# A change to a kernel

A Trainium2 kernel in Tile. Each change is traced through the code before it is run; then its result is given, and at the end why.

## The inputs

From the reference program:

~~~python
D_MODEL = 1024
BATCH = 1
SEQ = 256
DEPTH = 1
CHUNK = 64
EPS = 1e-6
GLA_HEADS = 4
GLA_DK = 128
GLA_DV = 128
GLA_LOWRANK = 16
GLA_TAU = 16.0
GLA_QK = GLA_HEADS * GLA_DK
GLA_V = GLA_HEADS * GLA_DV
SGU_GROUPS = 4
SGU_GROUP_DIM = 128
SGU_BLOCK = 128
SGU_W = SGU_GROUPS * SGU_GROUP_DIM
PEER_HEADS = 8
PEER_DKEY = 256
PEER_NKEYS = 128
PEER_TOPK = 16
PEER_EXPERTS = PEER_NKEYS * PEER_NKEYS
PEER_TOKEN_BLOCK = 128
IN_COLS = (GLA_QK, GLA_QK, GLA_V, GLA_V, GLA_LOWRANK, SGU_W, SGU_W, D_MODEL, D_MODEL)
IN_WIDTH = sum(IN_COLS)
GRID_W = 64
CTX_LEN = 256
RET_HEADS = 4
RET_DK = 256
RET_DV = 512
RET_CHUNK = 128
FOURIER_GROUPS = 4
FOURIER_DG = 256
D_FF = 2816
ROPE_BASE = 10000.0
N_MOD = 9
RET_QK = RET_HEADS * RET_DK
RET_V = RET_HEADS * RET_DV
FOURIER_W = FOURIER_GROUPS * FOURIER_DG
IN_COLS_2 = 2 * RET_QK + 2 * RET_V + FOURIER_W + 2 * D_MODEL
_drawn_inputs = setup_inputs
def setup_inputs(seed=0):
    out = dict(first_inputs(seed))
    for name, value in second_inputs(seed + 1).items():
        if name != "x":
            out[name + "_2"] = value
    return out
def setup_inputs(seed=0):
    import zlib
    import numpy as np
    out = dict(_drawn_inputs(seed))
    spreads = {}
    factors = {'gla_norm_g': 3.865,
     'sgu_ln_g': 6.014,
     'sgu_ln_b': 6.093,
     'sgu_b': 3.85,
     'final_g': 2.771,
     'c_ctx_2': 3.789,
     'b_ada_2': 3.154,
     'norm_ffn1_2': 8.0,
     'norm_mix_2': 8.0,
     'ret_gn_w_2': 25.823,
     'norm_ffn2_2': 31.095,
     'norm_final_2': 8.103}
    for name, (base, spread) in spreads.items():
        noise = np.random.default_rng([zlib.crc32(name.encode()), seed]).standard_normal(out[name].shape)
        drawn = base * np.exp(spread * noise) if base else spread * noise
        out[name] = __import__('jax').numpy.asarray(drawn.astype(out[name].dtype))
    for name, factor in factors.items():
        out[name] = (out[name] * factor).astype(out[name].dtype)
    return out
~~~

## The kernel

This version passes the check below. Parts that the changes do not touch are left out, as marked.

~~~python
from contextlib import ExitStack
import numpy as np
import concourse.bacc as _bacc
import concourse.bass as bass
import concourse.tile as _tile
from concourse import mybir
from concourse._compat import with_exitstack
from concourse.bass_utils import run_bass_kernel_spmd as _run
F32 = mybir.dt.float32
F32R = mybir.dt.float32r
F16 = mybir.dt.float16
U16 = mybir.dt.uint16
AF = mybir.ActivationFunctionType
ALU = mybir.AluOpType
AX = mybir.AxisListType
PSUM = bass.MemoryType.PSUM
P = 128
T = 256
D = 1024
KD = D // P
EPS = 1e-6
NEG = -3.0e38
NFF = 22
GSCALE = 16384.0
RAW = 3
EARLY = 4
GF = 20
VEC = [("norm1_g", 8), ("gla_norm_g", 4), ("norm2_g", 8), ("final_g", 8), ("b_ada_2", 72),
       ("norm_ffn1_2", 8), ("norm_mix_2", 8), ("ret_gn_w_2", 16), ("norm_ffn2_2", 8),
       ("norm_final_2", 8)]
VOFF = {}
_o = 0
for _n, _w in VEC:
    VOFF[_n] = _o
# ... lines 35 to 41 stand in the diff
        self.ahead_raw, self.ahead_split = ahead_raw, ahead_split
        self.row, self.ahead_row, self.row_end = None, 0, 0
        self.late, self.soon = [], []
    def later(self, fn, n=0):
        self.late.append([n, fn])
    def now(self):
        fs, self.soon = self.soon, []
        for f in fs:
            f()
    def settle(self):
        now = [f for n, f in self.late if n <= 0]
        self.late = [[n - 1, f] for n, f in self.late if n > 0]
        for f in now:
            f()
    def rows(self, pool, ahead, end):
        self.row, self.ahead_row, self.row_end = pool, ahead, end
    def run(self, items, begin=None):
        nc = self.nc
        units = [a for it in items if it[0] == "w" for a in (it[1] if isinstance(it[1], list) else [it[1]])]
        rows = [it[1] for it in items if it[0] == "r"]
        raws, splits, rowt = {}, {}, {}
        nd = ns = up = nr = ur = 0
        def fetch():
            nonlocal nd, ns, nr
            while nd < len(units) and nd < up + self.ahead_raw:
                raws[nd] = self.raw.tile([P, 1024], F32, name="raw", tag="raw")
                nc.sync.dma_start(out=raws[nd], in_=units[nd])
                nd += 1
            while nr < min(self.row_end, ur + self.ahead_row):
                rowt[nr] = self.row.tile([P, 1024], F32, name="row", tag="row", bufs=self.ahead_row)
                nc.gpsimd.dma_start(out=rowt[nr], in_=rows[nr])
                nr += 1
            while ns < len(units) and ns < min(up + self.ahead_split, nd):
                r = raws.pop(ns)
                hi = self.split.tile([P, 1024], F32R, name="whi", tag="whi")
                lo = self.split.tile([P, 1024], F32R, name="wlo", tag="wlo")
                nc.scalar.copy(hi, r)
                nc.vector.tensor_tensor(out=lo, in0=r, in1=hi, op=ALU.subtract)
                splits[ns] = (hi, lo)
                ns += 1
        if begin is not None:
            begin(fetch)
        for kind, ap, fn in items:
            fetch()
            if kind == "e":
                fn()
            elif kind == "r":
                fn(rowt.pop(ur))
                ur += 1
            elif isinstance(ap, list):
                fn([splits.pop(up + n) for n in range(len(ap))])
                up += len(ap)
                self.now()
                fetch()
                self.settle()
            else:
                fn(*splits.pop(up))
                up += 1
                self.now()
                fetch()
                self.settle()
        while self.late:
            self.settle()
class Halves:
    def __init__(self, t):
        self.t = t
    def __getitem__(self, key):
        p, d, t = key
        if isinstance(d, slice):
            n = d.start // 4
            return self.t[n][p, d.start - 4 * n:d.stop - 4 * n, t]
        return self.t[d // 4][p, d % 4, t]
def merge(main, fill, first=0, every=1.0):
    out, k, acc = [], 0, 0.0
    n = 0
    for it in main:
        out.append(it)
        if it[0] == "e":
            continue
        n += 1
# ... lines 122 to 124 left out
        while acc >= 1.0 and k < len(fill):
            out.append(fill[k])
# ... lines 127 to 129 left out
def spread_by(a, b):
    total = sum(c for c, _ in b)
    out, j, done = [], 0, 0.0
    for i, it in enumerate(a):
# ... lines 134 to 137 left out
        out.append(it)
# ... lines 139 to 141 left out
def spread(a, b):
    out, j = [], 0
    for i, it in enumerate(a):
# ... lines 145 to 148 left out
        out.append(it)
    return out
@with_exitstack
def body(ctx, tc, I, out):
# ... lines 153 to 161 left out
    em = Emit(nc, rawp, splp, RAW, 3)
# ... lines 163 to 180 left out
    state = Sx.enter_context(tc.tile_pool(name="state", bufs=1))
# ... lines 182 to 192 left out
    def scr(wk, shape=(P, 512)):
        return wk.tile(list(shape), F32, name="scr", tag="scr", bufs=NSCR[wk.name])
    def norm_sq(x, wk):
        def squares():
            for j in range(4):
                q = scr(wk)
# ... lines 199 to 201 left out
    def ones_sum(qs, bank=bankB):
        ps = bank()
        for j, q in enumerate(qs):
            for a in range(2):
                pe.matmul(ps[:, :T], ones, q[:, a * T:a * T + T], start=j + a == 0, stop=a == 1 and j == len(qs) - 1)
        return ps
    def qsum(qs):
        for a, b in ((0, 1), (2, 3), (0, 2)):
            dve.tensor_tensor(out=qs[a], in0=qs[a], in1=qs[b], op=ALU.add)
    def rstd_of(ps, n, width, wk):
        r = scr(wk)[:, :width]
        act.activation(out=r, in_=ps[:, :width], func=AF.Sqrt, bias=eps[:, 0:1], scale=1.0 / n)
        r2 = scr(wk)[:, :width]
        dve.reciprocal(out=r2, in_=r)
        return r2
    def apply_norm(x, r, gain, hi, lo, wk, shift=None, ks=range(KD)):
        late = []
        def low(k, n):
            if shift is None:
                dve.tensor_tensor(out=lo[:, k, :], in0=n, in1=hi[:, k, :], op=ALU.subtract)
            else:
                dve.scalar_tensor_tensor(out=lo[:, k, :], in0=n, scalar=shift[:, k:k + 1], in1=hi[:, k, :],
                                         op0=ALU.add, op1=ALU.subtract)
        for k in ks:
            n = wk.tile([P, T], F32, name="nn", tag="nn", bufs=2 if wk.name == "pb" else 3)
            dve.scalar_tensor_tensor(out=n, in0=x[:, k, :], scalar=gain[:, k:k + 1], in1=r,
                                     op0=ALU.mult, op1=ALU.mult)
            if shift is None:
                act.copy(hi[:, k, :], n)
            else:
                act.activation(out=hi[:, k, :], in_=n, func=AF.Identity, bias=shift[:, k:k + 1])
            late.append((k, n))
# ... lines 234 to 236 left out
    def parts(x, gain, y, wk, ready=None, pairs=range(4)):
        qs = []
        def his():
            for p in pairs:
                for d in (2 * p + 1, 2 * p):
                    if ready is not None:
                        ready(d)
                    act.activation(out=y[0][:, d, 0:T], in_=x[:, d, :], func=AF.Identity, scale=gain[:, d:d + 1])
        def lows():
            for p in pairs:
                for d in (2 * p + 1, 2 * p):
                    dve.scalar_tensor_tensor(out=y[1][:, d, 0:T], in0=x[:, d, :], scalar=gain[:, d:d + 1],
                                             in1=y[0][:, d, 0:T], op0=ALU.mult, op1=ALU.subtract)
        def squares():
            for p in pairs:
                qs.append(scr(wk))
                act.activation(out=qs[-1], in_=x[:, 2 * p:2 * p + 2, :].rearrange("p a t -> p (a t)"), func=AF.Square)
        return his, lows, squares, qs
    def parts_of(x, gain, y, wk, ready, then=None):
        his, lows, squares, qs = parts(x, gain, y, wk, ready)
# ... lines 257 to 261 left out
        return qs
# ... lines 263 to 272 left out
    def shift_parts(c0, y):
        sh = modx[:, c0:c0 + 8].unsqueeze(2).to_broadcast([P, KD, 2])
        act.copy(y[0][:, :, T:T + 2], sh)
        dve.tensor_tensor(out=y[1][:, :, T:T + 2], in0=sh, in1=y[0][:, :, T:T + 2], op=ALU.subtract)
    def root(ps, wk, scale=1.0 / D, bias=None):
# ... lines 278 to 280 left out
    def before(aps, y, keep, key, bank, width=T + 2):
# ... lines 282 to 303 left out
    def normed(x, gain, hi, lo, wk, shift=None):
        apply_norm(x, rstd_of(norm_sq(x, wk), D, T, wk), gain, hi, lo, wk, shift)
# ... lines 306 to 312 left out
    def split(src, hi, lo):
        act.copy(hi, src)
        dve.tensor_tensor(out=lo, in0=src, in1=hi, op=ALU.subtract)
    def split_half(src, hi, lo):
        act.activation(out=hi, in_=src, func=AF.Copy, scale=0.5)
        dve.scalar_tensor_tensor(out=lo, in0=src, scalar=0.5, in1=hi, op0=ALU.mult, op1=ALU.subtract)
# ... lines 319 to 338 left out
    def tm(aps, xs, evac, bank):
        box = {}
        items = []
        for u in range(4):
# ... lines 343 to 360 left out
            items.append(("w", aps[u], fn))
# ... lines 362 to 374 left out
    def ffn(w13, w2, x, wk, done, pre, rest=None):
        acc = Acc()
        hold = {}
        items = []
        W = T if rest is None else T + 2
        def gate(j):
# ... lines 381 to 386 left out
            else:
                ca, cb = shifted(pa_, w), shifted(pb_, w)
                u = E_["p"].tile([P, T], F32, name="nn", tag="nn", bufs=3)
# ... lines 390 to 395 left out
            def low():
                hold["m", j] = apair()
                split(s, *hold["m", j])
            if rest is None:
                em.later(low)
            elif j < 2:
                silu()
                em.soon += [prod, low]
# ... lines 404 to 440 left out
        def down(j):
            def fn(hi, lo):
# ... lines 443 to 445 left out
                if f is not None and j + 2 == NFF - 1:
                    em.soon.append(f)
# ... lines 448 to 455 left out
        items.append(("w", [w13[0], w13[NFF]], up0))
        if rest is not None:
            items.append(("e", None, begun))
        for j in range(1, NFF):
            items.append(("w", w13[NFF + j], up(j, 1)))
            items.append(("w", w13[j], up(j, 0)))
            if rest is None and j < NFF - 1:
                items.append(("w", w2[j - 1], down(j - 1)))
            elif rest is not None and 2 < j < NFF - 1:
                for n in (0, 1) if j == 3 else (j - 2,):
                    items.append(("w", w2[n], down(n)))
# ... lines 467 to 469 left out
        else:
            items.append(("w", w2[NFF - 3], down(NFF - 3)))
        items.append(("w", w2[NFF - 2], down(NFF - 2)))
        items.append(("w", w2[NFF - 1], down(NFF - 1)))
        return items
    hT = {}
    S = {}
    A = ExitStack()
    pa = A.enter_context(tc.tile_pool(name="pa", bufs=1))
# ... lines 479 to 521 left out
    for n in ("k1", "k2"):
        kT.append(state.tile([P, P], F32, name=n))
# ... lines 524 to 526 left out
    def begin(fetch):
        S["q"] = []
        for n, pairs in enumerate(([0, 1], [2], [3])):
            his, lows, squares, qs = parts(x0, V("norm1_g"), Y1(), pa, pairs=pairs)
# ... lines 531 to 533 left out
            S["q"] += qs
# ... lines 535 to 566 left out
    def ev_tm(dst):
        def f(i, t, ps):
            act.copy(dst[:, t, :], ps)
        return f
    def ev_alr(ps):
        act.copy(az[0:16, :], ps[0:16, :T])
# ... lines 573 to 582 left out
    def decay_logs():
        dve.tensor_scalar(out=lg, in0=dr, scalar1=0.0, scalar2=None, op0=ALU.min)
        dve.scalar_tensor_tensor(out=dr, in0=lg, scalar=2.0, in1=dr, op0=ALU.mult, op1=ALU.subtract)
        return dr
    def gla_z():
# ... lines 588 to 590 left out
        def exps():
            m, a = [], []
            for t in range(2):
                m.append(scr(pa))
                dve.tensor_scalar(out=m[t], in0=b[t], scalar1=0.0, scalar2=None, op0=ALU.min)
                a.append(scr(pa))
                dve.scalar_tensor_tensor(out=a[t], in0=m[t], scalar=2.0, in1=b[t], op0=ALU.mult, op1=ALU.subtract)
# ... lines 598 to 600 left out
        def lns(m, a):
# ... lines 602 to 604 left out
            dve.tensor_tensor(out=lg, in0=lg, in1=dr, op=ALU.subtract)
            for t in range(2):
                dve.tensor_tensor(out=m[t], in0=m[t], in1=a[t], op=ALU.subtract)
                dve.tensor_scalar(out=la[:, t, :], in0=m[t], scalar1=1.0 / 16.0, scalar2=None, op0=ALU.mult)
        em.later(exps)
    def gla_k(t):
        def f():
            ps = bankB()
            pe.matmul(ps, maskL, la[:, t, :], start=True, stop=True)
            def g():
                e = scr(pa)
# ... lines 616 to 620 left out
        ps = bankB()
# ... lines 622 to 626 left out
    def gla_kv(c):
        def f():
# ... lines 629 to 634 left out
            def g():
                if c == 0:
                    act.copy(st.rearrange("p h v -> p (h v)"), ps)
# ... lines 638 to 645 left out
    def gla_o(p):
        def f():
# ... lines 648 to 654 left out
            sq = scr(pa)
            def g():
                act.copy(o.rearrange("p a t -> p (a t)"), ps)
# ... lines 658 to 661 left out
    def gla_n():
# ... lines 663 to 665 left out
        def g():
            for p in range(2):
                r = scr(pa)
# ... lines 669 to 676 left out
    def gla_y(p):
        def f():
# ... lines 679 to 685 left out
            split(o, ya[0][:, 2 * p:2 * p + 2, :], ya[1][:, 2 * p:2 * p + 2, :])
        return ("e", None, f)
    vn = pa.tile([P, 2, 512], F32, name="vn")
    def sgu_st():
# ... lines 690 to 695 left out
        for t in range(2):
            sd = pa.tile([P, 2], F32, name="bsd", tag="bsd", bufs=2)
            act.activation(out=sd[:, 0:1], in_=S["mv", t][:, 1:2], func=AF.Sqrt, bias=eps[:, 0:1])
            S["sd", t] = sd
    def sgu_ln(t):
        def f():
            mv, sd = S["mv", t], S["sd", t]
            dve.reciprocal(out=sd[:, 1:2], in_=sd[:, 0:1])
            n = scr(pa)
            dve.scalar_tensor_tensor(out=mv[:, 1:2], in0=mv[:, 0:1], scalar=-1.0, in1=sd[:, 1:2],
                                     op0=ALU.mult, op1=ALU.mult)
            act.activation(out=n, in_=gsv[:, t, :], func=AF.Identity, scale=sd[:, 1:2], bias=mv[:, 1:2])
# ... lines 708 to 710 left out
    def sgu_mix(p):
        def f():
            ps = bankB()
            for gg in range(2):
                g = 2 * p + gg
                for b in range(2):
                    c0 = gg * T + b * P
                    pe.matmul(ps[:, c0:c0 + P], vn[:, b, g * P:g * P + P], wsT[:, g, :], start=True, stop=True)
            def h():
                m = scr(pa, (P, 2, 2, P))
# ... lines 721 to 725 left out
                em.later(lambda: split(y, yb[0][:, 2 * p:2 * p + 2, :], yb[1][:, 2 * p:2 * p + 2, :]))
# ... lines 727 to 755 left out
    def branch(u, y, is_b):
        def fn(hi, lo):
# ... lines 758 to 765 left out
            def g():
# ... lines 767 to 769 left out
                else:
                    t = scr(pa, (P, 2, T))
# ... lines 772 to 809 left out
    items = merge(main, [ada(j, (1,)) for j in range(32)], first=4, every=0.66)
# ... lines 811 to 819 left out
    def open_b():
# ... lines 821 to 823 left out
        pb = Bx.enter_context(tc.tile_pool(name="pb", bufs=1))
# ... lines 825 to 828 left out
        for s_ in range(2):
            for t in range(2):
                B["s", s_, t] = pb.tile([P, 8, P], F32, name=f"s{s_}{t}", tag=f"s{s_}{t}", bufs=1)
                B["v", s_, t] = pb.tile([P, 8, 16], F32, name=f"v{s_}{t}")
                B["i", s_, t] = pb.tile([P, 8, 16], U16, name=f"i{s_}{t}")
# ... lines 834 to 836 left out
    def ctx_norm(name, c0):
        st = {}
        def a():
            pb, x = B["p"], B["ctx"]
            g = pb.tile([P, KD], F32, name="gc", tag="gc", bufs=2)
            dve.scalar_tensor_tensor(out=g, in0=modc[:, c0 + 8:c0 + 16], scalar=1.0, in1=V(name),
# ... lines 843 to 845 left out
            st["g"], st["q"] = g, [q2[:, 0, :], q2[:, 1, :], scr(pb), scr(pb)]
            for j, q in enumerate(st["q"]):
                act.activation(out=q, in_=x[:, 2 * j:2 * j + 2, :].rearrange("p a t -> p (a t)"), func=AF.Square)
        def b():
            st["r"] = rstd_of(ones_sum(st["q"]), D, T, B["p"])
        def c(k0, k1):
            apply_norm(B["ctx"], st["r"], st["g"], B["n"][0], B["n"][1], B["p"], shift=modc[:, c0:c0 + 8],
                       ks=range(k0, k1))
        return [a, b, lambda: c(0, 3), lambda: c(3, 6), lambda: c(6, 8)]
    def ev_qc(j):
        def f(ps):
            q = B["p"].tile([P, T], F32, name="qc", tag="qc", bufs=3)
            act.copy(q, ps[:, :T])
            B["qc", j] = q
        return f
    def score(j):
        def f():
# ... lines 863 to 866 left out
            def g():
                for t in range(2):
                    act.copy(B["s", j % 2, t][:, j // 2, :], ps[:, t * P:t * P + P])
# ... lines 870 to 883 left out
    def topk(t, h):
        def f():
            top16([(B["s", s_, t][:, h, :], B["v", s_, t][:, h, :], B["i", s_, t][:, h, :]) for s_ in range(2)], P)
        return ("e", None, f)
    SEG = [(0, 1, 16, 0), (1, 3, 8, 16), (4, 4, 4, 40), (8, 8, 1, 56)]
    def cand(t):
        def f():
            c = B["p"].tile([P, 8, 64], F32, name="cand", tag="cand", bufs=1)
            for a0, na, nb, c0 in SEG:
                dve.tensor_tensor(
                    out=c[:, :, c0:c0 + na * nb].rearrange("p h (a b) -> p h a b", a=na),
# ... lines 895 to 902 left out
    def pick(t, s_):
        def a():
# ... lines 905 to 908 left out
            dve.tensor_copy(key, B["i", s_, t])
            if s_ == 0:
# ... lines 911 to 913 left out
                dve.tensor_tensor(out=st[:, :, 1:16], in0=key[:, :, 1:16], in1=key[:, :, 0:15], op=ALU.subtract)
# ... lines 915 to 925 left out
        def b():
            pos, key = B["eq"]
            eq = B["p"].tile([P, P, 16], F16, name="peq", tag="peq", bufs=1)
            dve.tensor_tensor(out=eq, in0=pos.unsqueeze(2).to_broadcast([P, P, 16]),
                              in1=(starts if s_ == 0 else iota[:, 0:16, 0]).unsqueeze(1).to_broadcast([P, P, 16]),
                              op=ALU.is_ge if s_ == 0 else ALU.is_equal)
# ... lines 932 to 936 left out
        def d():
            eq, key = B["eq"]
            B["x", s_, t] = B["p"].tile([P, P], F32, name=f"x{s_}", tag=f"x{s_}", bufs=1)
            dve.tensor_reduce(out=B["x", s_, t], in_=eq, axis=AX.X, op=ALU.add)
        return [(0.6, [("e", None, a)])] + [(2.2, [("e", None, f)]) for f in (b, c, d)]
    def gates(t):
        def a():
# ... lines 944 to 947 left out
            dve.tensor_tensor(out=e, in0=v, in1=v[:, :, 0:1].to_broadcast([P, 8, 16]), op=ALU.subtract)
            act.activation(out=e, in_=e, func=AF.Exp)
            B["e"] = e
        def b():
# ... lines 952 to 964 left out
            dve.tensor_tensor(out=l32, in0=e2, in1=h32, op=ALU.subtract)
# ... lines 966 to 1010 left out
    def gbuilds(half, groups):
        out_, late = [], None
        for g in groups:
            a, b = gbuild(half, g)
            out_.append([a] + ([late] if late else []))
# ... lines 1016 to 1038 left out
    def ev_kc(c):
        def f(ps):
            t = B["p"].tile([P, T], F32, name="qc", tag="qc", bufs=3)
            act.copy(t, ps[:, :T])
            act.dma_start(out=kD[:, c, :], in_=t)
        return f
    def ev_vc(h):
        def f(i, t, ps):
            v = scr(B["p"])
# ... lines 1048 to 1072 left out
    items.append(fm2(I["wq"][4:6], X2, [ev_qc(4), ev_qc(5)]))
    for j in range(6, 16):
        if j < 8:
            items += [score(2 * j - 12), score(2 * j - 11)]
        items.append(fm(I["wq"][j], X2, ev_qc(j)))
        items.append(score(j - 2))
        if j % 2 == 0 and j > 6:
            items.append(topk(0, j // 2 - 4))
# ... lines 1081 to 1098 left out
    cu.append(fm2(I["wqk"][8:10], XC, [ev_kc(0), ev_kc(1)]))
# ... lines 1100 to 1119 left out
        em.rows(Cx.enter_context(tc.tile_pool(name="prow", bufs=1)), 2, 112)
# ... lines 1121 to 1136 left out
    def ready(b, a):
        ah, al = apair()
        split(a, ah, al)
# ... lines 1140 to 1155 left out
    E_ = {}
    Ex = ExitStack()
    def open_pd():
# ... lines 1159 to 1161 left out
        pd = Ex.enter_context(tc.tile_pool(name="pd", bufs=1))
# ... lines 1163 to 1187 left out
    def rest_c():
        pd, x, h1, qs, fg = E_["p"], E_["x"], E_["h1"], E_["q"], V("final_g")
        ps = bankA()
        for k in range(KD):
            pe.matmul(ps[:, :T], E_["w"][:, k, :], qs[k // 2][:, (k % 2) * T:(k % 2) * T + T], start=k == 0,
# ... lines 1193 to 1196 left out
        def add(a, b):
            dve.tensor_tensor(out=qs[a], in0=qs[a], in1=qs[b], op=ALU.add)
        def sum_x():
            s1 = ones_sum(qs[:1])
            E_["r1"] = scr(pd)[:, :T]
            act.activation(out=E_["r1"], in_=s1[:, :T], func=AF.Sqrt, bias=eps[:, 0:1], scale=1.0 / D)
# ... lines 1203 to 1212 left out
    def late_norm(x, c0, n0):
        def f(d):
# ... lines 1215 to 1217 left out
            n, sh = scr(E_["p"])[:, :T], modx[:, c0 + d:c0 + d + 1]
# ... lines 1219 to 1221 left out
            em.later(lambda: dve.scalar_tensor_tensor(out=lo[:, d, :], in0=n, scalar=sh, in1=hi[:, d, :],
                                                      op0=ALU.add, op1=ALU.subtract), 1)
# ... lines 1224 to 1231 left out
    after = {1: 0, 61: 31}
# ... lines 1233 to 1252 left out
    def gain_of(pl, name, c0):
        g = pl.tile([P, KD], F32, name="gain", tag="gain", bufs=3)
        dve.scalar_tensor_tensor(out=g, in0=modx[:, c0:c0 + 8], scalar=1.0, in1=V(name), op0=ALU.add, op1=ALU.mult)
        return g
    def half_gate(c0, factor):
        hg = E_["p"].tile([P, KD], F32, name="hg", tag="hg", bufs=2)
        dve.tensor_scalar(out=hg, in0=modx[:, c0:c0 + 8], scalar1=factor, scalar2=None, op0=ALU.mult)
# ... lines 1260 to 1266 left out
    def x_prep(name, c0, g0, factor, y):
        E_["hg"] = half_gate(g0, factor)
        E_["g"] = gain_of(E_["p"], name, c0 + 8)
        E_["y"] = y()
        shift_parts(c0, E_["y"])
# ... lines 1272 to 1281 left out
    M = {}
    Mx, Kx, Ax = ExitStack(), ExitStack(), ExitStack()
    def open_d():
# ... lines 1285 to 1288 left out
        M["f"] = pm.tile([P, 2, D], F32, name="ftm")
        M["y"] = [(pm.tile([P, 4, T], F32R, name=f"yh{n}"), pm.tile([P, 4, T], F32R, name=f"yl{n}")) for n in range(2)]
        pk = Kx.enter_context(tc.tile_pool(name="pk", bufs=1))
# ... lines 1292 to 1295 left out
        M["D"] = pk.tile([P, 4, 2, 384], F32, name="D")
        M["rope"] = pk.tile([P, 2, T], F32, name="rope")
        pool.dma_start(out=M["rope"], in_=I["tab"][:, 0:2 * T].rearrange("p (a t) -> p a t", a=2))
# ... lines 1299 to 1305 left out
        E_["fp"] = E_["fx"].enter_context(tc.tile_pool(name="pf", bufs=1))
    def f1_done(acc):
        x_parts(acc)
    def open_r():
        E_["fx"].close()
        M["r"] = Ax.enter_context(tc.tile_pool(name="pr", bufs=1))
    def ev_gate(name, j):
        def f(ps):
# ... lines 1314 to 1316 left out
            u = pd.tile([P, T], F32, name="nn", tag="nn", bufs=3)
# ... lines 1318 to 1329 left out
    def dist_x():
        pf = E_["fp"]
        w = pf.tile([P, 2, 384], F32, name="dw", tag="dw", bufs=1)
        k = pf.tile([P, 2, 384], F32, name="dk", tag="dk", bufs=1)
# ... lines 1334 to 1349 left out
    def decay_x(h):
        powers([M["D"][:, h, n, :] for n in range(2)], h)
    def decay_x2(h):
        e = M["D"][:, h, :, :]
        dve.tensor_tensor(out=e, in0=e, in1=M["dk"], op=ALU.mult)
        dve.tensor_tensor(out=e[:, 0, :], in0=e[:, 0, :], in1=e[:, 1, :], op=ALU.add)
    def decay_c(h):
        if h % 2 == 0:
            M["de"] = E_["fp"].tile([P, 2, 384], F32, name="de", tag="dk" if h else "dx", bufs=1)
        e = M["D"][:, h, 1, :], M["de"][:, h % 2, :]
        powers(e, h)
        em.later(lambda: dve.tensor_tensor(out=e[0], in0=e[0], in1=e[1], op=ALU.add), 1)
    def qk(h, which):
        def rot(ps):
            M["ps"] = ps
        def rot2(ps1):
# ... lines 1366 to 1368 left out
            t = [scr(pd, (P, 2, T)) for _ in range(2)]
# ... lines 1370 to 1372 left out
            dve.tensor_tensor(out=dst[:, 2 * h, :], in0=t[0][:, 0, :], in1=t[1][:, 1, :], op=ALU.subtract)
# ... lines 1374 to 1385 left out
            if j == 3:
                table(AF.Sqrt)
        return fm(I["wg"][4 * h + j], XN, ev)
    def att_s(h):
        def f():
            sc = M["r"].tile([P, 4, T], F32, name="sc", tag="sc", bufs=1)
            for p in range(2):
                ps = bankB()
                src = M["kx"] if p == 0 else M["kc"]
                for t in range(2):
                    for eo in range(2):
                        c = 2 * h + eo
                        pe.matmul(ps[:, t * T:t * T + T], src[:, c, t * P:t * P + P], M["qx"][:, c, :],
                                  start=eo == 0, stop=eo == 1)
                for t in (1, 0):
                    m0 = P * (1 - t)
                    dve.tensor_tensor(out=sc[:, 2 * p + t, :], in0=ps[:, t * T:t * T + T],
                                      in1=M["D"][:, h, p, m0:m0 + T], op=ALU.mult)
            M["sc", h] = sc
        return ("e", None, f)
    def att_o(h):
        def f():
            sc = M.pop(("sc", h))
            pd = E_["p"]
            s = None
            ns = []
            for p in range(2):
                ps = bankB()
                for cc in range(2):
                    c = 2 * p + cc
                    for jt in range(4):
                        pe.matmul(ps[:, cc * T:cc * T + T], M["vx" if jt < 2 else "vc"][:, jt % 2, h, c * P:c * P + P], sc[:, jt, :],
                                  start=jt == 0, stop=jt == 3)
                q = scr(pd)
                act.activation(out=q, in_=ps, func=AF.Square)
                n = M["r"].tile([P, 2, T], F32, name="on", tag="on", bufs=2)
                for cc in range(2):
                    c = 2 * p + cc
                    dve.scalar_tensor_tensor(out=n[:, cc, :], in0=ps[:, cc * T:cc * T + T],
                                             scalar=V("ret_gn_w_2")[:, 4 * h + c:4 * h + c + 1],
                                             in1=E_["h1"][:, 4 * (h % 2) + c, :], op0=ALU.mult, op1=ALU.mult)
                ns.append(n)
                if s is None:
                    s = q
                else:
                    dve.tensor_tensor(out=q, in0=s, in1=q, op=ALU.add)
                    s = q
            M["o", h] = (ns, s)
        return ("e", None, f)
    def att_n(h):
        def f():
            ns, s = M.pop(("o", h))
            pd = E_["p"]
            p2 = bankB()
            pe.matmul(p2[:, :T], ones, s[:, :T], start=True, stop=False)
            pe.matmul(p2[:, :T], ones, s[:, T:], start=False, stop=True)
            r = rstd_of(p2, 512, T, pd)
            yh, yl = M["y"][h % 2]
            for p in range(2):
                n = ns[p]
                dve.tensor_tensor(out=n, in0=n, in1=r.unsqueeze(1).to_broadcast([P, 2, T]), op=ALU.mult)
                split(n, yh[:, 2 * p:2 * p + 2, :], yl[:, 2 * p:2 * p + 2, :])
        return ("e", None, f)
    accr = Acc()
    def pret(h, c):
        def fn(hi, lo):
            yh, yl = M["y"][h % 2]
            k = 4 * h + c
            accr.step(hi, lo, yh[:, c, :], yl[:, c, :], k == 0, k == 15)
            if k == 15:
                for d in ORDER:
                    dve.scalar_tensor_tensor(out=M["sga"][:, d, :], in0=M["sga"][:, d, :], scalar=1.0,
                                             in1=accr.o(d), op0=ALU.add, op1=ALU.mult)
        return fn
    def ev_f(g):
        def f(i, t, ps):
            act.copy(M["f"][:, t, g * 512:g * 512 + 512], ps)
        return f
    def open_four():
        Ax.close()
# ... lines 1466 to 1475 stand in the diff
        def f():
# ... lines 1477 to 1500 stand in the diff
            t = scr(E_["p"])[:, :T]
            dve.scalar_tensor_tensor(out=t, in0=M["sgf"][:, j, :], scalar=1.0, in1=ps[:, :T],
                                     op0=ALU.add, op1=ALU.mult)
            dve.tensor_tensor(out=t, in0=t, in1=M["sga"][:, j, :], op=ALU.add)
            em.later(lambda: split_half(t, M["m"][0][:, j, :], M["m"][1][:, j, :]))
        return f
    accm = Acc()
    def mixout(k):
        def fn(hi, lo):
            if k == 1:
                x_prep("norm_ffn2_2", 48, 40, 1.0, lambda: npair(npool, "n", T + 2))
            accm.step(hi, lo, M["m"][0][:, k, :], M["m"][1][:, k, :], k == 0, k == KD - 1)
            if k == KD - 1:
                x_parts(accm)
        return fn
    def open_f2():
        Kx.close()
        Mx.close()
# ... lines 1519 to 1527 stand in the diff
        r = rstd_of(norm_sq(x, pd), D, T, pd)
        for d in range(KD):
            o = pd.tile([P, T], F32, name="nn", tag="nn", bufs=3)
            dve.scalar_tensor_tensor(out=o, in0=x[:, d, :], scalar=V("norm_final_2")[:, d:d + 1], in1=r,
                                     op0=ALU.mult, op1=ALU.mult)
            nc.sync.dma_start(out=out[:, d, :], in_=o)
    YN = lambda: E_["y"]
    f1 = ffn(I["f13a"], I["f2a"], YN, lambda: E_["fp"], f1_done, "x", rest_c)
    f1[-2:-2] = [("e", None, lambda: x_prep("norm_mix_2", 24, 16, 0.5, lambda: ypair(M["k"], "vx")))]
    items += f1
    YB = lambda: E_["y"]
    def mix_first():
        x_rest(AF.Exp)
        for j in range(2):
            em.later(lambda j=j: ev_gate("sga", j)(M["b", 0, j]))
        late_norm(E_["x"], 24, 3)
        em.later(dist_x, 1)
        for h in range(4):
            em.later(lambda h=h: decay_x(h), 3 + 2 * h)
            em.later(lambda h=h: decay_x2(h), 15 + 2 * h)
        em.later(dist_c, 16)
        for h in range(4):
            em.later(lambda h=h: decay_c(h), 20 + 2 * h)
    items += [before(I["wga"][0:2], lambda: E_["y"], M, 0, bankB), ("e", None, mix_first)]
    items += [unit_y(I["wga"][j], ev_gate("sga", j)) for j in range(2, 8)]
    items += [unit_y(I["wgf"][j], ev_gate("sgf", j)) for j in range(8)]
    for h in range(4):
        items += tm(I["wv"][4 * h:4 * h + 4], [XN], ev_v(h), bankA)
    items.append(("e", None, open_r))
    for h in range(4):
        items += qk(h, 1)
    items.append(("e", None, lambda: em.later(lambda: dve.tensor_scalar(
        out=M["rope"], in0=M["rope"], scalar1=1.0 / 16.0, scalar2=None, op0=ALU.mult), 0)))
    for h in range(4):
        items += qk(h, 0)
    for g in range(2):
        items += tm(I["wf"][4 * g:4 * g + 4], [XN], ev_f(g), bankA)
    gu = [[gunit(h, j) for j in range(4)] for h in range(4)]
    pr = [[("w", I["pr"][4 * h + c], pret(h, c)) for c in range(4)] for h in range(4)]
# ... lines 1567 to 1576 stand in the diff
    items += ffn(I["f13b"], I["f2b"], YN, lambda: E_["fp"], f2_done, "x", x_rest)
    em.run(items, begin)
    E_["fx"].close()
    Ex.close()
def _cols(w):
    c = w.shape[1] // P
    return w.reshape(KD, P, c, P).transpose(2, 1, 0, 3).reshape(c, P, 1024)
def _moving(w):
    c = w.shape[1] // 512
    return w.reshape(4, 2, P, c, 512).transpose(3, 0, 2, 1, 4).reshape(c * 4, P, 1024)
def _fmv(v):
    return v.reshape(-1, P).T
def _tables():
    f = np.float32
    n = 64
    inv = (np.float32(10000.0) ** (-np.arange(n, dtype=f) / f(n))).astype(f)
    t = np.arange(T)
    row, col = (t // 64).astype(f), (t % 64).astype(f)
    ang = np.concatenate([inv[:, None] * row[None], inv[:, None] * col[None]], 0).astype(f)
# ... lines 1596 to 1606 stand in the diff
    alr = np.concatenate([seg(2048, 2064), np.zeros((D, P - 16), np.float32)], 1)
    w1 = np.concatenate([
        _moving(seg(512, 1024)), _cols(alr), _moving(seg(1024, 1536)), _cols(seg(0, 512)),
        _moving(seg(2576, 3088)), _cols(seg(2064, 2576)), _cols(seg(1536, 2048)),
        _cols(seg(3088, 4112)), _cols(seg(4112, 5136)),
    ], 0)
    def br(w):
# ... lines 1614 to 1619 stand in the diff
        "cc": np.concatenate([x["c_2"], x["c_ctx_2"][None]], 0),
        "vec": np.concatenate([_fmv(x[n].reshape(-1)) for n, _ in VEC], 1),
        "sgu_ln_g": x["sgu_ln_g"][0], "sgu_ln_b": x["sgu_ln_b"][0], "sgu_b": x["sgu_b"][0].reshape(-1),
        "decay": np.concatenate([x["decay_fwd_2"][0], x["decay_bwd_2"][0]]),
        "wgu": np.concatenate([x["w_gate_up"][0], x["b_gate"]], 0),
        "wsT": x["sgu_w"][0].transpose(2, 0, 1),
        "tab": _tables(),
        "w1": w1, "wa": br(x["w_branch_a"][0]), "wb": br(x["w_branch_b"][0]),
        "wo": x["w_out"][0].reshape(KD, P, D),
        "wq": _cols(x["peer_wq"][0]),
        "k1": x["peer_k1"][0].T, "k2": x["peer_k2"][0].T,
        "pu": x["peer_u"][0].reshape(P, P, KD, P).transpose(0, 3, 2, 1).reshape(P, P, 1024),
        "pv": x["peer_v"][0].reshape(P, P, D),
        "ada": x["w_ada_2"][0].T.reshape(72, P, D),
        "f13a": _cols(x["w13_ffn1_2"][0]), "f2a": x["w2_ffn1_2"][0].reshape(NFF, P, D),
        "f13b": _cols(x["w13_ffn2_2"][0]), "f2b": x["w2_ffn2_2"][0].reshape(NFF, P, D),
# ... lines 1636 to 1642 stand in the diff
def _program(arrays):
    nc = _bacc.Bacc("TRN2", target_bir_lowering=False, num_devices=1)
    aps = {n: nc.dram_tensor(n + "_dram", v.shape, F32, kind="ExternalInput").ap() for n, v in arrays.items()}
    out = nc.dram_tensor("out_dram", (P, KD, T), F32, kind="ExternalOutput").ap()
    with _tile.TileContext(nc) as tc:
        body(tc, aps, out)
    return nc
def kernel(**inputs):
    arrays = _arrays({n: np.asarray(v) for n, v in inputs.items()})
    nc = _program(arrays)
    r = _run(nc, [{n + "_dram": v for n, v in arrays.items()}], core_ids=[0])
    o = np.asarray(r.results[0]["out_dram"])
    return np.ascontiguousarray(o.transpose(2, 1, 0).reshape(1, T, D))
~~~

## The check

Each version is built for the chip and then run in the instruction-level simulator with its race detector on. The run must end, and the outputs must be finite and agree with the reference within bounds. A version can fail by a data race, a semaphore race, a deadlock, NaN or inf, wrong values, a read of memory that it has not written, or a refusal by the build. The simulator fills memory that was never written with NaN and refuses most reads of bytes that still belong to an earlier tile. Tile gives a tile its slot at its first write; tiles of one tag take their slots in the order in which the code first writes them, while other ready work may be reordered; a deadlock over slots is found when the kernel is built.

## Change 1, to the kernel above

~~~diff
--- before.py
+++ after.py
@@ -35,7 +35,6 @@
     _o += _w
 NVEC = _o
 ROW = [("sgu_ln_g", 512), ("sgu_ln_b", 512), ("sgu_b", 512), ("decay", 8)]
-CONST = [("cos", 256), ("sin", 256), ("csl", 1024), ("cd", 512), ("sd", 512)]
 class Emit:
     def __init__(self, nc, raw, split, ahead_raw, ahead_split):
         self.nc, self.raw, self.split = nc, raw, split
@@ -1466,10 +1465,10 @@
         Kx.close()
         po = Kx.enter_context(tc.tile_pool(name="po", bufs=1))
         M["po"] = po
-        M["csl"] = po.tile([P, 2, 512], F32, name="csl")
-        M["cd"] = po.tile([P, 2, 2, T], F32, name="cd")
-        pool.dma_start(out=M["csl"], in_=I["tab"][:, 512:1536].rearrange("p (a t) -> p a t", a=2))
-        pool.dma_start(out=M["cd"], in_=I["tab"][:, 1536:2560].rearrange("p (s a t) -> p s a t", s=2, a=2))
+        M["csl"] = po.tile([P, 2, 258], F32, name="csl")
+        M["cd"] = po.tile([P, 3, 2, P], F32, name="cd")
+        pool.dma_start(out=M["csl"], in_=I["tab"][:, 512:1028].rearrange("p (a t) -> p a t", a=2))
+        pool.dma_start(out=M["cd"], in_=I["tab"][:, 1028:1796].rearrange("p (s a t) -> p s a t", s=3, a=2))
         M["fo"] = npair(po, "fo")
         M["m"] = npair(po, "m")
     def four1(g, a):
@@ -1477,24 +1476,29 @@
             ps = bankB()
             c = 2 * g + a
             for t in range(2):
-                pe.matmul(ps, M["f"][:, t, c * P:c * P + P], M["csl"][:, t, :], start=t == 0, stop=t == 1)
-            q = M["po"].tile([P, 512], F32, name="pq", tag="pq", bufs=4)
-            act.copy(q, ps)
+                pe.matmul(ps[:, 0:258], M["f"][:, t, c * P:c * P + P], M["csl"][:, t, :], start=t == 0, stop=t == 1)
+            q = M["po"].tile([P, 258], F32, name="pq", tag="pq", bufs=4)
             M["pq", c] = q
+            em.later(lambda: act.copy(q, ps[:, 0:258]))
         return ("e", None, f)
     def four2(g):
         def f():
             ps = bankB()
-            for oc in range(2):
-                n = 0
+            for s_ in range(3):
                 for a in range(2):
-                    for s_ in range(2):
-                        pe.matmul(ps[:, oc * T:oc * T + T], M["cd"][:, s_, a, oc * P:oc * P + P],
-                                  M["pq", 2 * g + a][:, s_ * T:s_ * T + T], start=n == 0, stop=n == 3)
-                        n += 1
-            q = scr(E_["p"], (P, 2, T))
-            act.copy(q.rearrange("p a t -> p (a t)"), ps)
-            split(q, M["fo"][0][:, 2 * g:2 * g + 2, :], M["fo"][1][:, 2 * g:2 * g + 2, :])
+                    c0 = 129 * (s_ == 2)
+                    pe.matmul(ps[:, s_ * 129:s_ * 129 + 129], M["cd"][:, s_, a, :],
+                              M["pq", 2 * g + a][:, c0:c0 + 129], start=a == 0, stop=a == 1)
+            q = M["po"].tile([P, 129], F32, name="qs", tag="qs", bufs=2)
+            o = scr(E_["p"], (P, 2, T))
+            def parts():
+                for n in range(2):
+                    p_ = ps[:, n * 129:n * 129 + 129]
+                    dve.tensor_tensor(out=o[:, n, 0:129], in0=p_, in1=q, op=ALU.add if n else ALU.subtract)
+                    dve.tensor_tensor(out=o[:, n, 255:128:-1], in0=p_[:, 1:128], in1=q[:, 1:128],
+                                      op=ALU.subtract if n else ALU.add)
+                em.later(lambda: split(o, M["fo"][0][:, 2 * g:2 * g + 2, :], M["fo"][1][:, 2 * g:2 * g + 2, :]))
+            em.later(lambda: (act.copy(q, ps[:, 258:387]), parts()))
         return ("e", None, f)
     def ev_four(j):
         def f(ps):
@@ -1519,9 +1523,6 @@
         E_["fp"] = E_["fx"].enter_context(tc.tile_pool(name="pf2", bufs=1))
     def f2_done(acc):
         add = add_to_x(acc, half_gate(64, 0.5))
-        zz = E_["p"].tile([P, T], F32, name="nn", tag="nn", bufs=3)
-        dve.tensor_tensor(out=zz[:, 0:127], in0=E_["r"][:, 255:128:-1], in1=E_["r"][:, 0:127], op=ALU.add)
-        dve.tensor_tensor(out=zz[:, 255:128:-1], in0=E_["r"][:, 255:128:-1], in1=E_["r"][:, 0:127], op=ALU.subtract)
         for d in ORDER:
             add(d)
         x, pd = E_["x"], E_["p"]
@@ -1567,10 +1568,10 @@
     items += gu[0][:2] + [att_s(0)] + gu[0][2:]
     items += [att_o(0)] + gu[1][:1] + [att_s(1), att_n(0)] + gu[1][1:] + [att_o(1)] + pr[0]
     items += [att_s(2), att_n(1)] + gu[2] + [att_o(2)] + pr[1]
-    items += [att_s(3), att_n(2)] + gu[3] + [att_o(3)] + pr[2][:1] + [att_n(3)] + pr[2][1:]
-    items += [("e", None, open_four), four1(0, 0), four1(0, 1)] + pr[3]
-    items += [four1(1, 0), four1(1, 1), four2(0), four1(2, 0), four1(2, 1), four2(1), four1(3, 0), four1(3, 1),
-              four2(2), four2(3)]
+    items += [att_s(3), att_n(2)] + gu[3] + [att_o(3)] + pr[2][:1] + [att_n(3)] + pr[2][1:2]
+    items += [("e", None, open_four)] + pr[2][2:3] + [four1(0, 0), four1(0, 1)] + pr[2][3:]
+    items += [four1(1, 0), four1(1, 1), four2(0)] + pr[3][:1] + [four1(2, 0), four1(2, 1), four2(1)] + pr[3][1:2]
+    items += [four1(3, 0), four1(3, 1), four2(2)] + pr[3][2:3] + [four2(3)] + pr[3][3:]
     items += [fm(I["pf"][j], lambda: M["fo"], ev_four(j)) for j in range(8)]
     items += [("w", I["wo2"][k], mixout(k)) for k in range(8)]
     items.append(("e", None, open_f2))
@@ -1596,11 +1597,11 @@
     k = np.arange(T)
     w = 2.0 * np.pi * ((k[:, None] * k[None, :]) % T) / T
     c, s = np.cos(w) / 16.0, np.sin(w) / 16.0
-    cl = np.concatenate([c, s], 1).reshape(2, P, 512).transpose(1, 0, 2).reshape(P, 1024)
-    cd = c.reshape(2, P, T).transpose(1, 0, 2).reshape(P, 512)
-    sd = (-s).reshape(2, P, T).transpose(1, 0, 2).reshape(P, 512)
+    cl = np.concatenate([c[:, :129], s[:, :129]], 1).reshape(2, P, 258).transpose(1, 0, 2).reshape(P, 516)
+    cm = np.concatenate([c[:, P:P + 1], c[:, 1:P]], 1)
+    fd = np.stack([m.reshape(2, P, P) for m in (c[:, :P], cm, s[:, :P])], 0).transpose(2, 0, 1, 3).reshape(P, 768)
     a64 = ang.astype(np.float64)
-    return np.concatenate([np.cos(a64), np.sin(a64), cl, cd, sd], 1).astype(f)
+    return np.concatenate([np.cos(a64), np.sin(a64), cl, fd], 1).astype(f)
 def _arrays(x):
     w_in = x["w_in"][0]
     seg = lambda a, b: w_in[:, a:b]
@@ -1614,6 +1615,7 @@
         return w.reshape(4, P, 4, 2, P).transpose(2, 1, 3, 0, 4).reshape(4, P, 1024)
     w2 = x["w_in_2"][0]
     eo = np.concatenate([h * 256 + np.concatenate([np.arange(0, 256, 2), np.arange(1, 256, 2)]) for h in range(4)])
+    fr = np.concatenate([g * 256 + np.concatenate([np.arange(129), np.arange(255, 128, -1)]) for g in range(4)])
     a = {
         "x": x["x"][0].reshape(T, KD, P).transpose(2, 1, 0),
         "ctx": x["ctx_2"][0].reshape(T, KD, P).transpose(2, 1, 0),
@@ -1636,7 +1638,7 @@
         "wqk": np.concatenate([_cols(w2[:, 0:1024][:, eo]), _cols(w2[:, 1024:2048][:, eo])], 0),
         "wv": _moving(w2[:, 2048:4096]), "wg": _cols(w2[:, 4096:6144]),
         "wf": _moving(w2[:, 6144:7168]), "wga": _cols(w2[:, 7168:8192]), "wgf": _cols(w2[:, 8192:9216]),
-        "pr": x["p_ret_2"][0].reshape(16, P, D), "pf": _cols(x["p_four_2"][0]),
+        "pr": x["p_ret_2"][0].reshape(16, P, D), "pf": _cols(x["p_four_2"][0][fr]),
         "wo2": x["w_out_2"][0].reshape(KD, P, D),
     }
     return {k: np.ascontiguousarray(v) for k, v in a.items()}
~~~

### Trace

1. Hunks in order.
 - The name `CONST` is removed; it is a host list.
 - `open_four`: tile `csl` becomes [P,2,258] and `cd` becomes [P,3,2,P]; the two DMAs read `tab` columns 512:1028 and 1028:1796.
 - `four1`: 258 columns of a `bankB` bank, tag `pq` at 258 wide with 4 buffers, the copy put into `em.later`.
 - `four2`: three column blocks of 129, new tag `qs` with 2 buffers, `scr` tile `o`, a deferred copy and sums, and a split deferred once more.
 - `f2_done`: the `zz` lines go.
 - Item list: `open_four`, `four1`, `four2` are interleaved with `pr[2]` and `pr[3]`.
 - `_tables`: new `cl` and `fd`. `_arrays`: rows of `pf` permuted by `fr`.

2. Table widths. Cos and sin take 512 columns, `cl` takes 2*258 = 516, up to 1028, and `fd` takes 3*2*128 = 768, up to 1796. These are exactly the DMA bounds. `fd` is stacked as (3,2,128,128) and transposed by (2,0,1,3), giving row, s, a, column, which matches `"p (s a t) -> p s a t"`. The last dimension is contiguous. No mismatch.

3. Is the half-spectrum algebra right? With A = C·Qc and B = S·Qs, the value at feature o and token l is A−B. A is even in both o and l; B is odd in both.
 - Block 0 holds A for o = 0..127.
 - Block 1 (`cm`) holds A for o = 128, then 1..127.
 - Block 2 holds B for o = 0..127, from columns 129..257 of `pq`, since `c0 = 129 * (s_ == 2)`.
 - For n = 0, tokens 0..128 get A−B and tokens 255..129 get A+B from l = 1..127. Both runs count 127 elements.
 - For n = 1, partition j is feature 256−j: A+B for the low tokens and A−B for the mirrored ones. Partition 0 is feature 128, where B is 0, and row 0 of `q` is B at o = 0, also 0.
 - `fr` lists 0..128, then 255..129, so index 128+j is 256−j.
 The row order agrees with the operand order.

4. Operand legality. The PSUM columns end at 387, that is 1548 bytes, inside one 2 KiB bank. The first matmul of each 129-column block has `start` and the blocks run one after another; a later block's start clears only written-bits, not data, by the Trainium skill's PSUM page, and earlier blocks are already complete. Each DVE sum takes one PSUM input (`p_`) and one SBUF input (`q`), within the one-PSUM-input rule. The reversed output stays inside the row of 256. Nothing illegal found.

5. Is each `pq` written before `four2` reads it? `run` calls `fn` for an "e" item with no `settle`; a "w" item does `fn`, `now`, `fetch`, `settle`.
 - `four1(0,0)` and `four1(0,1)` queue copies; `pr[2][3]` settles them; `four2(0)` then reads them.
 - Copies 2 and 3 settle at `pr[3][0]`, before `four2(1)`.
 - Copies 4 and 5 settle at `pr[3][1]`, before `four2(2)`.
 - Copies 6 and 7 settle at `pr[3][2]`, before `four2(3)`.
 Slots: c = 4 reuses slot 0, written at `pr[3][1]`, after `four2(0)` has read it. The four buffers suffice.

6. `bankB` rotation. Three banks are open between settles (two `four1`, one `four2`). The allocator's line is left out, so its depth is not known here. The deferred copies and sums depend only on work already traced, so a wait for a bank ends when its copy and, in `four2`, its sums have run; no cycle is visible.

7. Is each part of `fo` written before the `pf` units read it? `settle` first forms the list `now`, then runs `for f in now: f()`. Anything queued by such a call with a plain `em.later(fn)` lands in `self.late` and waits for the next settle. `four2` uses two levels: `em.later(lambda: (act.copy(q, ps[:, 258:387]), parts()))`, and inside `parts` another `em.later(lambda: split(o, ...))`. So the split needs two "w" items after the "e" item.
 - g = 0: sums at `pr[3][0]`, split at `pr[3][1]`.
 - g = 1: sums at `pr[3][1]`, split at `pr[3][2]`.
 - g = 2: sums at `pr[3][2]`, split at `pr[3][3]`.
 - g = 3: sums at `pr[3][3]`, split at the settle of the next "w" item, which is `fm(I["pf"][0], ...)`.

8. What does the `pf[0]` item do before that settle? Its branch is `fn(*splits.pop(up))`, then `self.now()`, `fetch()`, `self.settle()`. Its `fn` is the contraction of `pf[0]` with `lambda: M["fo"]`. The body of `fm` is left out; it receives the weight halves as arguments and its `evac` gets a PSUM result, which `ev_four` uses as `ps[:, :T]`. `_cols` puts all 8 row blocks of the weight into one [P,1024] unit, so the sum takes all eight k blocks of `fo`, including 6 and 7. Could another line drain the queue first? `fetch` only issues loads and splits weights, and `now` runs only `soon`. None runs the split.

9. State of those bytes. `fo` comes from `npair(po, "fo")`, a pool opened in `open_four` after `Kx.close()`. Blocks 0..5 have been written by the splits of g = 0, 1, 2; blocks 6 and 7 have no writer yet. Tile derives its waits from accesses as they are traced, so the split traced afterwards becomes a write that follows the read, and no wait can make the matmuls of `pf[0]` see it. In the earlier code `four2` split at once, so this dependence existed; the second deferral removed it. The affected read is of 2 blocks by 256 columns in each of the hi and lo tiles, on every schedule.

10. Remaining places. `open_four` now precedes `pr[2][2]`, yet `pret` reads `M["y"]`, allocated from `pm`, which stays open to `open_f2`. `att_n(3)`, the last writer of `M["y"]`, comes after `pr[2][0]` and before `open_four`. Removing `zz` takes away only two writes to a tile not read in the printed code. The tables shrink, so space is no worse: `csl` goes from 4096 to 2064 bytes, `cd` from 4096 to 3072, and `qs` adds 2*516.

11. Weighing. The algebra, widths and `pq` order hold. The one certain fault is that the first `pf` unit contracts over `fo` blocks 6 and 7 before their split has been issued. The simulator should stop at that read, of bytes either left by an earlier tile in the reused pool space or never written. NaN or wrong values would be only the later form of the same fault. The remaining doubt is the unseen body of `fm`. The forecast is a failure by a read of unwritten memory.

Verdict before the run: it reads memory that it has not written, or goes out of bounds (chance of passing: 6 in 100).

### Result

The version read memory that it had not written, or went out of bounds.

~~~text
RuntimeError: Attempt to read data for sbuf tensor fohi_21892 (id: 2949) accessed memory that's potentially conflicting with
  - kc_16626 (line 1293, id: 2244)
~~~

## Trying a fix

Steps 7 to 9 found it: fohi_21892 in the message is the hi tile of `fo`, whose unsplit blocks 6 and 7 still hold bytes of kc_16626. A repair must trace the g = 3 split before `pf[0]`; dropping only that group's second deferral does so.

~~~diff
--- before.py
+++ after.py
@@ -1498,5 +1498,9 @@
                     dve.tensor_tensor(out=o[:, n, 255:128:-1], in0=p_[:, 1:128], in1=q[:, 1:128],
                                       op=ALU.subtract if n else ALU.add)
-                em.later(lambda: split(o, M["fo"][0][:, 2 * g:2 * g + 2, :], M["fo"][1][:, 2 * g:2 * g + 2, :]))
+                low = lambda: split(o, M["fo"][0][:, 2 * g:2 * g + 2, :], M["fo"][1][:, 2 * g:2 * g + 2, :])
+                if g == 3:
+                    low()
+                else:
+                    em.later(low)
             em.later(lambda: (act.copy(q, ps[:, 258:387]), parts()))
         return ("e", None, f)
~~~

The settle of `pr[3][3]` now runs the copy, the sums and the split of g = 3, so all eight blocks of `fo` have writers before `pf[0]` is traced. No tile, buffer or byte is added. The remaining risk is a second fault that the stop hid, in the left-out `fm` or in the half-spectrum values, but the algebra of step 3 holds on recounting, so a pass is likely. Chance of passing: 92 in 100.

The patched version passed the check.

The run confirms that all of `fo` is now written before `pf[0]` reads it, and the half-spectrum values pass with it; the patched version was not run on a chip. The patch cures the fault and adds no wait beyond the missing dependence. It gives up the second deferral of the split for g = 3 alone. Queuing the copy and `parts` with `em.soon` in `four2` would be another place to mend, since `now` would then run the sums and the following `settle` of the same item the split.

## Why change 1 failed

The rule comes from the code of `run` and `settle`: `settle` builds `now` before calling it, so a function queued from inside it with a plain `em.later(fn)` waits for the settle of the next "w" item, whose own `fn` runs first.

A chip would be harmed too (not run): the split is traced after the read, so no wait makes the matmul see it, and old bytes enter the sum. The kernel before the change was protected by `four2` calling `split` at once.

The trace in hindsight. The forecast was right, by the right cause. Step 7 decided it, by counting one "w" item for the sums and a second for the split; step 8 closed the last way out, that `now` or `fetch` might drain the queue.

Steps 2, 4 and 5 hold on recounting: 512+516 = 1028, 1028+768 = 1796, 3*129 = 387 columns or 1548 bytes, and the `pq` copies settle in time for every `four2`.

Step 8 rested on the left-out body of `fm`, and step 6 on the left-out depth of `bankB`. The message settles step 11's alternative: the bytes still counted as those of an earlier tile. The patched version still opens three banks between "w" items and passed, so the banks caused no deadlock there. The trace named no second fault, and none showed.

To carry over. When work is moved into a deferred queue, count the drains each nested deferral needs, and check that every write a read depends on is traced before that read. Where the read stands in an item's own `fn`, as in `pf[0]`, a write that runs in that same item's `settle` comes too late.
